# A change to a kernel

A Trainium2 kernel in Tile. Each change is traced through the code before it is run; then its result is given, and at the end why.

## The inputs

From the reference program:

~~~python
D_MODEL = 1024
BATCH = 1
SEQ = 512
DEPTH = 4
N_MIXERS = 3
D_FF = 4 * D_MODEL
Q_BLOCK = 128
ROPE_BASE = 10000.0
EPS = 1e-6
NEG_INF = -1e30
MLA_HEADS = 8
MLA_Q_RANK = 256
MLA_KV_RANK = 128
MLA_NOPE = 128
MLA_ROPE = 64
MLA_V = 128
SB_HEADS = 16
SB_HEAD_DIM = D_MODEL // SB_HEADS
RET_HEADS = 4
RET_KEY_DIM = D_MODEL // RET_HEADS
RET_VAL_DIM = 2 * D_MODEL // RET_HEADS
RET_CHUNK = 128
N_MLA_LAYERS = (DEPTH + 2) // 3
N_SB_LAYERS = (DEPTH + 1) // 3
N_RET_LAYERS = DEPTH // 3
DEPTH_2 = 1
HEAD_DIM = 64
ROPE_DIMS = HEAD_DIM // 4
ROPE_THETA = 500000.0
NORM_EPS = 1e-6
NEG_INF_2 = -1e30
NSA_HEADS = 8
NSA_KV_GROUPS = 2
NSA_Q_PER_KV = NSA_HEADS // NSA_KV_GROUPS
CMP_BLOCK = 32
CMP_STRIDE = 16
CMP_HIDDEN = 256
SLC_BLOCK = 64
SLC_TOPN = 16
FORCE_SCORE = 1e3
WIN = 512
NSA_QBLOCK = 64
DIL_PATTERNS = ((128, 1), (512, 4), (2048, 16))
DIL_GROUPS = len(DIL_PATTERNS)
DIL_HEADS_PER_GROUP = 4
DIL_WIDTH = DIL_HEADS_PER_GROUP * HEAD_DIM
DIL_BLOCK = 128
def setup_inputs(seed=0):
    out = dict(first_inputs(seed))
    for name, value in second_inputs(seed + 1).items():
        if name != "x":
            out[name + "_2"] = value
    return out
def setup_inputs(seed=0):
    import zlib
    import numpy as np
    out = dict(_drawn_inputs(seed))
    spreads = {}
    factors = {'mla_q_norm': 4.087,
     'ret_gn_g': 2.841,
     'norm1_g_2': 5.163,
     'nsa_q_norm_2': 8.0,
     'nsa_k_norm_2': 8.0,
     'cmp_pe_k_2': 8.0,
     'cmp_pe_v_2': 7.553,
     'dil_q_norm_2': 8.0,
     'dil_k_norm_2': 8.0,
     'norm2_g_2': 13.544}
    for name, (base, spread) in spreads.items():
        noise = np.random.default_rng([zlib.crc32(name.encode()), seed]).standard_normal(out[name].shape)
        drawn = base * np.exp(spread * noise) if base else spread * noise
        out[name] = __import__('jax').numpy.asarray(drawn.astype(out[name].dtype))
    for name, factor in factors.items():
        out[name] = (out[name] * factor).astype(out[name].dtype)
    return out
~~~

## The kernel

This version passes the check below. Parts that the changes do not touch are left out, as marked.

~~~python
import math
import numpy as np
import concourse.bass as bass
import concourse.tile as tile
from concourse import mybir
F32 = mybir.dt.float32
F32R = mybir.dt.float32r
BF = mybir.dt.bfloat16
I32 = mybir.dt.int32
U32 = mybir.dt.uint32
AF = mybir.ActivationFunctionType
OP = mybir.AluOpType
AX = mybir.AxisListType
PSUM = bass.MemoryType.PSUM
# ... lines 15 to 25 left out
def weave(*lists):
    items = []
    for li, l in enumerate(lists):
        for k, f in enumerate(l):
            items.append(((k + 0.5) / len(l), li, k, f))
    for it in sorted(items, key=lambda z: z[:3]):
        it[3]()
def along(*lists):
    items = []
    for li, l in enumerate(lists):
        total, at = sum(z[1] for z in l), 0.0
        for k, (f, n) in enumerate(l):
            items.append(((at + 0.5 * n) / total, li, k, f))
            at += n
    return [it[3] for it in sorted(items, key=lambda z: z[:3])]
class Net:
# ... lines 42 to 48 stand in the diff
        mm(out, l[0], r[1], start=False, stop=False)
        mm(out, l[1], r[0], start=False, stop=stop)
    def split(self, hi, lo, src, hi_eng="act", lo_eng="dve"):
        nc = self.nc
        if hi_eng == "act":
            nc.scalar.activation(hi, src, AF.Copy)
        else:
            nc.vector.tensor_copy(hi, src)
        if lo_eng == "dve":
            nc.vector.tensor_sub(lo, src, f32(hi))
        else:
            nc.gpsimd.tensor_sub(lo, src, f32(hi))
    def stage(self):
        self.sn += 1
        if self.wide and self.sn % 10 in (1, 4, 6, 9):
            return self.g.tile([128, 1024], F32, tag="mod", bufs=4, name="ug")
        if self.wide and self.sn % 10 in (2, 5, 8):
            return self.g.tile([128, 1024], F32, tag="y", bufs=4, name="uy")
        return self.g.tile([128, 1024], F32, tag="wst", bufs=3, name="wst")
    def wload(self, src, k, n, lo_eng="pool", x=None):
        nc = self.nc
        st = self.stage()
        nc.sync.dma_start(st[:, : k * n], src)
        if x is None:
            self.wn += 1
            x = self.wn % (3 + self.wxn) >= 3
        pool, bufs = (self.wx, self.wxn) if x and self.wxn else (self.g, 3)
        hi = pool.tile([128, 1024], F32R, tag="whi", bufs=bufs, name="whi")
        lo = pool.tile([128, 1024], F32R, tag="wlo", bufs=bufs, name="wlo")
        self.split(hi[:, : k * n], lo[:, : k * n], st[:, : k * n], "act", lo_eng)
        v = lambda t: t[:, : k * n].rearrange("p (k n) -> p k n", k=k)
        return v(hi), v(lo)
# ... lines 81 to 90 left out
        for _ in range(3):
# ... lines 92 to 98 left out
    def small(self, shape, tag, bufs=4, dt=F32):
        return self.g.tile(shape, dt, tag=tag, bufs=bufs, name=tag)
    def sumsq(self, src, acc, n=1024):
        j = self.g.tile([128, 512], BF, tag="junk", bufs=1, name="junk")
        self.nc.scalar.activation(j[:, :n], src, AF.Square, accum_out=acc)
    def ps(self):
        return self.pp.tile([128, 512], F32, tag="ps", bufs=2, name="ps")
    def tp(self):
        return self.pp.tile([128, 512], F32, tag="tp", bufs=2, name="tp")
    def row_bank(self):
        self.rn += 1
        return self.ps() if self.rn % 2 else self.tp()
    def acc(self):
        return self.pp.tile([128, 512], F32, tag="acc", bufs=4, name="acc")
    def transpose_into(self, src_blocks, hi, lo, bank=None):
        nc = self.nc
        p = self.acc() if bank is None else bank
        n = len(src_blocks)
        for j, s in enumerate(src_blocks):
            nc.tensor.transpose(p[:, j * 128 : (j + 1) * 128], s, self.ident)
        pv = p[:, : n * 128]
        if len(hi.shape) == 3:
            pv = pv.rearrange("p (n c) -> p n c", n=n)
        self.split(hi, lo, pv)
    def setup(self):
        nc, g, a = self.nc, self.g, self.a
        ident = g.tile([128, 128], F32, tag="ident", bufs=1, name="ident")
        nc.sync.dma_start(ident, a["ident"])
        self.ident = ident
# ... lines 128 to 131 left out
        m = g.tile([128, 1024], F32, tag="hnat", bufs=2, name="mtmp")[:, :256].rearrange("p (m c) -> p m c", m=2)
# ... lines 133 to 135 left out
        c = g.tile([128, 1024], F32, tag="hnat", bufs=2, name="c")[:, :8]
# ... lines 137 to 147 left out
    def rope_tables(self, col, signed):
        nc = self.nc
        cs = self.g.tile([128, 1024], F32, tag="mod", bufs=4, name="cs")
        cos, sin = cs[:, :512], cs[:, 512:]
        ia = self.g.tile([128, 1024], F32, tag="hnat", bufs=2, name="ia")
        kr = self.g.tile([128, 1024], F32, tag="hnat", bufs=2, name="kr")
# ... lines 154 to 158 left out
        for t, off, add in ((cos, 0.25, math.pi / 2), (sin, 0.0, 0.0)):
# ... lines 160 to 172 left out
        acc = g.tile([128, 1024], F32, tag="adacc", bufs=1, name="adacc")
        for k in range(8):
            st = g.tile([128, 1024], F32, tag="wst", bufs=3, name="wst")
# ... lines 176 to 180 left out
        b = g.tile([128, 1024], F32, tag="hnat", bufs=2, name="adb")
        nc.sync.dma_start(b, a["ada_b"][i, m : m + 1, :].to_broadcast([128, 1024]))
        out = g.tile([128, 1024], F32, tag="mod", bufs=4, name="mod")
        gi = {1: 0, 2: 1, 4: 2, 5: 3}.get(m)
        if gi is not None:
            ng = g.tile([128, 1024], F32, tag="ng", bufs=1, name="ng")
# ... lines 187 to 197 left out
    def new_hT(self):
        hi = self.g.tile([128, 8, 512], F32R, tag="hThi", bufs=1, name="hThi")
        lo = self.g.tile([128, 8, 512], F32R, tag="hTlo", bufs=1, name="hTlo")
        return hi, lo
    def pre_norm(self, t, A, B, hT, h=None, eng=("pool", "dve", "dve")):
# ... lines 203 to 206 left out
            h = self.g.tile([128, 1024], F32, tag="hnat", bufs=2, name="hnat")
# ... lines 208 to 212 left out
        sl = slice(t * 128, t * 128 + 128)
# ... lines 214 to 227 left out
    def mm_nat(self, lhs, unit, nk, evac, tail=8, lo_eng="pool", unit_k=2):
        nu = nk // unit_k
        nt = min(tail // unit_k, nu)
        for half in range(2):
# ... lines 232 to 250 left out
        with self.tc.tile_pool(name="ffn%d" % i, bufs=1) as p:
# ... lines 252 to 285 left out
                def lhs(k, t):
                    gh, gl = gs[c * FT + k]
                    sl = slice(t * 128, t * 128 + 128)
                    return gh[:, sl], gl[:, sl]
# ... lines 290 to 313 left out
        uv = self.g.tile([128, 1024], F32, tag="hnat", bufs=2, name="uv")
# ... lines 315 to 319 left out
    def pair(self, pool, tag, bufs, shape=(128, 512)):
        return (pool.tile(list(shape), F32R, tag=tag + "h", bufs=bufs, name=tag + "h"),
                pool.tile(list(shape), F32R, tag=tag + "l", bufs=bufs, name=tag + "l"))
    def mla(self, j, hT, done, mid):
        nc, a, tc = self.nc, self.a, self.tc
        scale = 192.0 ** -0.5
        with tc.tile_pool(name="mla%d" % j, bufs=1) as p:
            self.wx, self.wxn = p, 2
            cos, sin = self.rope_tables(0, True)
            gn = self.g.tile([128, 1024], F32, tag="ng", bufs=1, name="gn")
# ... lines 330 to 343 left out
                ln = self.g.tile([128, 1024], F32, tag="hnat", bufs=2, name="ln")
# ... lines 345 to 369 left out
            W, Q, KK, PE_, PR, PS = {}, {}, {}, {}, {}, {}
# ... lines 371 to 400 left out
            def rows(h):
                rs = slice(h % 2 * 64, h % 2 * 64 + 64)
                PS[h] = [None] * 4
                def row(t):
                    n = 128 * (t + 1)
                    m = max(n, 256)
                    sl = slice(t * 128, n)
                    qq, kk, qpe = Q[h], KK[h], PE_[h // 2]
                    ps = self.row_bank()
                    self.mm3(ps[:, :m], (qq[0][:, sl], qq[1][:, sl]), (kk[0][:, :m], kk[1][:, :m]), True, False)
                    self.mm3(ps[:, :m], (qpe[0][rs, sl], qpe[1][rs, sl]), (kpe[0][rs, :m], kpe[1][rs, :m]), False, False)
                    nc.tensor.matmul(ps[:, sl], self.identb, self.masks[:, 0], start=False, stop=True)
                    PS[h][t] = self.softmax_row(p, ps, t, scale)
                return [lambda t=t: row(t) for t in range(4)]
            def out(h):
                c0 = (h % 4) * 128
                v = V[h // 4]
                return self.attend(p, PS[h], lambda jj: (v[jj][:, 0, c0 : c0 + 128], v[jj][:, 1, c0 : c0 + 128]), oT[0][:, h], oT[1][:, h])
# ... lines 419 to 437 left out
            def lhs(k, t):
                sl = slice(t * 128, t * 128 + 128)
                return oT[0][:, k, sl], oT[1][:, k, sl]
            self.mm_nat(lhs, lambda half, u: a["mla_out"][j, half, u], 8, done)
            self.wx, self.wxn = None, 0
    def sb(self, j, hT, done, mid):
        nc, a, tc, g = self.nc, self.a, self.tc, self.g
        scale = 64.0 ** -0.5
        with tc.tile_pool(name="sb", bufs=1) as po:
            oTf = po.tile([128, 8, 512], F32, tag="oTf", bufs=1, name="oTf")
            with tc.tile_pool(name="sbi", bufs=1) as p:
# ... lines 449 to 451 left out
                V, QK, PS = {}, {}, {}
# ... lines 453 to 497 left out
                def out(h):
                    c0 = (h // 2 % 2) * 128
                    rs = slice(h % 2 * 64, h % 2 * 64 + 64)
                    v = V[h // 4]
                    return self.attend(p, PS[h], lambda jj: (v[jj // 2][:, jj % 2, 0, c0 : c0 + 128], v[jj // 2][:, jj % 2, 1, c0 : c0 + 128]),
                                       oTf[rs, h // 2], None, rs)
# ... lines 504 to 520 left out
        oT = [self.new_hT()]
# ... lines 522 to 526 left out
        def lhs(k, t):
            sl = slice(t * 128, t * 128 + 128)
            d = oT[k // 8]
            return d[0][:, k % 8, sl], d[1][:, k % 8, sl]
        self.mm_nat(lhs, unit, nk, done)
    def ret(self, j, hT, done, mid):
        nc, a, tc, g = self.nc, self.a, self.tc, self.g
        with tc.tile_pool(name="ret", bufs=1) as po:
            oTf = po.tile([128, 16, 512], F32, tag="oTf", bufs=1, name="oTf")
            cos, sin = self.rope_tables(1, False)
            with tc.tile_pool(name="reti", bufs=1) as p:
                GD, QK, V, SD, SG = {}, {}, {}, {}, {}
                def consts(h):
                    gd = g.tile([128, 1024], F32, tag="ng", bufs=1, name="gd")
# ... lines 541 to 552 left out
                        u = g.tile([128, 1024], F32, tag="hnat", bufs=2, name="u")
                        v = g.tile([128, 1024], F32, tag="hnat", bufs=2, name="v")
# ... lines 555 to 578 left out
                    def use(t, ps):
                        vt = g.tile([128, 2, 512], F32R, tag="y", bufs=4, name="v")
                        self.split(vt[:, 0], vt[:, 1], ps)
                        V[h][t] = vt
                    tokens(a["ret_vg"][j, 0, h], use)
                def gates(h):
                    SG[h] = [None] * 4
                    def use(t, ps):
                        s_ = p.tile([128, 512], F32, tag="sg", bufs=4, name="sg")
                        nc.scalar.activation(s_, ps, AF.Silu)
                        nc.gpsimd.tensor_mul(s_, s_, GD[h][0])
                        SG[h][t] = s_
# ... lines 591 to 601 left out
                        sf = g.tile([128, 1024], F32, tag="hnat", bufs=2, name="sf")
# ... lines 603 to 606 left out
                def out(h):
                    def tok(t):
                        ps = self.row_bank()
                        sd, v, sg = SD[h], V[h], SG[h][t]
# ... lines 611 to 617 left out
                    def tr(t):
                        sg = SG[h][t]
                        pt = self.acc()
# ... lines 621 to 635 left out
            with tc.tile_pool(name="reto", bufs=1) as p2:
                self.out_proj(oTf, 16, lambda half, u: a["ret_out"][j, half, u], done, p2)
    def softmax_row(self, p, ps, t, scale, gate=None):
# ... lines 639 to 647 left out
        nc.scalar.activation(e, ps, AF.Exp, bias=sm[:, 1:2], scale=scale, accum_out=sm[:, 2:3])
# ... lines 649 to 653 left out
    def attend(self, p, P, V, ohi, olo, rows=slice(0, 128), po=None, first=True, last=True):
        nc = self.nc
        st = {"po": po}
        pts = [None] * 4
        def tr(jj):
            n = 512 - 128 * jj
            if jj == 3:
                pt = self.pair(p, "pz", 1, (128, 256))
# ... lines 662 to 664 left out
            else:
                pt = self.pair(p, "pt", 2)
                pt = d = [z[:, :n] for z in pt]
            self.transpose_into([P[t][:, jj * 128 : (jj + 1) * 128] for t in range(jj, 4)], d[0], d[1])
            pts[jj] = pt
        def pv(jj):
            if st["po"] is None:
                st["po"] = [self.acc()]
            o = st["po"][0]
            self.mm3(o[:, min(jj, 2) * 128 :], V(jj), pts[jj], first and jj == 0, last and jj == 3)
        def fin():
            if last:
                o = st["po"][0][rows]
                if olo is None:
                    nc.scalar.activation(ohi, o, AF.Copy)
                else:
                    self.split(ohi, olo, o)
        return [lambda: tr(0), lambda: tr(1), lambda: (pv(0), tr(2)), lambda: (pv(1), tr(3)), lambda: pv(2), lambda: (pv(3), fin())]
    def bcast(self, src, n, tag="mod", bufs=4):
# ... lines 684 to 694 stand in the diff
        if np_ < 128:
            nc.vector.memset(ss, 64.0)
        nc.vector.reduce_sum(ss[:np_, :nh], V3(sq), axis=AX.X)
        r = self.rstd([ss[:, :nh]], nh, 64)[:np_]
        nc.vector.tensor_tensor(V3(nat), V3(ps), r[:, :, None].to_broadcast([np_, nh, 64]), op=OP.mult)
        nc.gpsimd.tensor_mul(nat, nat, gain)
        v = V3(nat)[:, :, 0:16]
        A = w[:np_, 512 : 512 + nh * 16].rearrange("p (h d) -> p h d", d=16)
        B = w[:np_, 640 : 640 + nh * 16].rearrange("p (h d) -> p h d", d=16)
        bc = lambda s, d: s[:, None, :].to_broadcast([np_, nh, d])
        nc.vector.tensor_tensor(A, v, bc(cs[:, 0:16], 16), op=OP.mult)
        nc.vector.tensor_tensor(B[:, :, 0:8], v[:, :, 8:16], bc(cs[:, 16:24], 8), op=OP.mult)
# ... lines 707 to 712 stand in the diff
            w = self.wload(units[u], ku, n)
            for kk in range(ku):
                k = u * ku + kk
# ... lines 716 to 790 stand in the diff
                rm = p.tile([128, 1], F32, tag="rm", bufs=1, name="rm")
                nc.sync.dma_start(rm, a["rowmask"])
                gq = self.bcast(a["q_gain"], 512)
# ... lines 794 to 811 stand in the diff
                    self.split(vt[:, 0], vt[:, 1], ps)
                    V.append(vt)
                gates = p.tile([128, 4, 24], F32, tag="gates", bufs=1, name="gates")
                for t, ps in enumerate(self.natural(lhs, a["nsa_g"], 8, 24)):
                    nc.scalar.activation(gates[:, t], ps[:, :24], AF.Sigmoid)
                gc = gates[:, 0].rearrange("p (h b) -> p h b", b=3)[:, :, 0]
                nc.vector.tensor_scalar(gc, gc, rm[:, 0:1], None, op0=OP.mult)
                PS, PO = {}, {}
                def small(h):
                    pr, g_ = h // 2, h // 4
                    rs = slice(h % 2 * 64, h % 2 * 64 + 64)
                    Pc = []
                    def row(t):
                        ps = self.row_bank()
                        sl = slice(t * 128, t * 128 + 128)
                        self.mm3(ps[:, :32], (qT[0][rs, pr, sl], qT[1][rs, pr, sl]), (kc[0][rs, g_], kc[1][rs, g_]), True, False)
                        nc.tensor.matmul(ps[:, :32], self.identb, cmb[:, t], start=False, stop=True)
                        e = p.tile([128, 32], F32, tag="Pc", bufs=8, name="Pc")
                        self.gated_row(e, ps[:, :32], scale, gates[:, t, 3 * h : 3 * h + 1])
                        Pc.append(e)
                    def use():
                        pt = self.acc()
                        for t in range(4):
                            nc.tensor.transpose(pt[:32, t * 128 : t * 128 + 128], Pc[t], self.ident)
                        pct = tuple(z[:32] for z in self.pair(p, "pt", 2))
                        self.split(pct[0], pct[1], pt[:32])
                        PO[h] = [self.acc()]
                        self.mm3(PO[h][0], (vc[0][:, g_], vc[1][:, g_]), pct, True, False)
                    return [lambda t=t: row(t) for t in range(4)], use
                def rows(h, br):
                    pr, kx = h // 2, 2 * br + h // 4
                    rs = slice(h % 2 * 64, h % 2 * 64 + 64)
                    PS[h, br] = [None] * 4
                    def row(t):
                        n = 128 * (t + 1)
                        m = max(n, 256)
                        sl = slice(t * 128, n)
                        ps = self.row_bank()
                        self.mm3(ps[:, :m], (qT[0][rs, pr, sl], qT[1][rs, pr, sl]), (kT[0][rs, kx, :m], kT[1][rs, kx, :m]), True, False)
                        nc.tensor.matmul(ps[:, sl], self.identb, self.masks[:, 0], start=False, stop=True)
                        PS[h, br][t] = self.softmax_row(p, ps, t, scale, gates[:, t, 3 * h + 1 + br : 3 * h + 2 + br])
                    return [lambda t=t: row(t) for t in range(4)]
                def out(h, br):
                    c0 = (2 * br + h // 4) * 128
                    rs = slice(h % 2 * 64, h % 2 * 64 + 64)
                    return self.attend(p, PS[h, br], lambda jj: (V[jj][:, 0, c0 : c0 + 128], V[jj][:, 1, c0 : c0 + 128]),
                                       oT[rs, h // 2], None, rs, PO[h], False, br == 1)
                uses = {}
                for s in range(17):
                    L = []
                    if s >= 1:
                        h, br = divmod(s - 1, 2)
                        if br == 0:
                            uses[h]()
                        L.append(out(h, br))
                    if s < 16:
                        h, br = divmod(s, 2)
                        L.append(rows(h, br))
# ... lines 870 to 877 stand in the diff
        with tc.tile_pool(name="dil", bufs=1) as p:
            rp = p.tile([128, 4, 32], F32, tag="rp", bufs=1, name="rp")
            nc.sync.dma_start(rp, a["rope2"][5:9].rearrange("t p c -> p t c"))
            mk = p.tile([128, 8, 128], BF, tag="mk", bufs=1, name="mk")
            m = self.g.tile([128, 1024], F32, tag="hnat", bufs=2, name="m")
# ... lines 883 to 902 stand in the diff
                PS = {}
                def rows(hh):
                    rs = slice(hh * 64, hh * 64 + 64)
                    PS[hh] = [None] * 4
                    def row(b):
                        sl = slice(b * 128, b * 128 + 128)
                        q = lambda x: (qT[0][rs, x, sl], qT[1][rs, x, sl])
                        ps = self.row_bank()
                        self.mm3(ps, q(0), (kT[0][rs, 0], kT[1][rs, 0]), True, False)
                        for c in range(4):
                            nc.tensor.matmul(ps[:, c * 128 : c * 128 + 128], self.identb, mk[:, b - c + 3], start=False, stop=c == 3)
                        p2 = self.row_bank()
                        for x in (1, 2):
                            o2 = p2[:, x * 128 - 128 : x * 128]
                            self.mm3(o2, q(x), (kT[0][rs, x, sl], kT[1][rs, x, sl]), True, False)
                            nc.tensor.matmul(o2, self.identb, self.masks[:, 0] if x == 1 else mk[:, 7], start=False, stop=True)
                        sm = p.tile([128, 8], F32, tag="smd", bufs=4, name="smd")
                        nc.vector.reduce_max(sm[:, 0:1], ps, axis=AX.X)
                        nc.vector.reduce_max(sm[:, 1:2], p2[:, :256], axis=AX.X)
# ... lines 922 to 926 left out
                        nc.vector.tensor_add(sm[:, 6:7], sm[:, 4:5], sm[:, 5:6])
                        nc.vector.reciprocal(sm[:, 7:8], sm[:, 6:7])
                        nc.gpsimd.tensor_scalar(e0, e0, sm[:, 7:8], None, op0=OP.mult)
# ... lines 930 to 936 stand in the diff
                        if c == 0:
                            st["po"] = self.acc()
                        pt = self.pair(p, "pt", 2)
                        self.transpose_into([PS[hh][b][0][:, c * 128 : c * 128 + 128] for b in range(4)], pt[0], pt[1])
                        st["pt", c] = pt
                    def near2(c):
                        self.mm3(st["po"], (V[c][:, 0, 0:128], V[c][:, 1, 0:128]), st["pt", c], c == 0, False)
                    def far(x):
                        pt = self.pair(p, "pt", 2)
                        self.transpose_into([PS[hh][b][1][:, x * 128 - 128 : x * 128] for b in range(4)], pt[0], pt[1])
                        st["pt", x + 3] = pt
                    def far2(x):
                        pt = st["pt", x + 3]
                        for b in range(4):
                            sl = slice(b * 128, b * 128 + 128)
                            self.mm3(st["po"][:, sl], (V[b][:, 0, x * 128 : x * 128 + 128], V[b][:, 1, x * 128 : x * 128 + 128]), (pt[0][:, sl], pt[1][:, sl]), False, x == 2 and b == 3)
                        if x == 2:
# ... lines 954 to 1007 stand in the diff
                    sl = slice(half * 512, half * 512 + 512)
                    nc.vector.tensor_add(self.x[t][:, sl], ps, self.x[t][:, sl])
                    if half == 1:
                        if t == 0:
                            st["hT"] = self.new_hT()
# ... lines 1013 to 1016 left out
                mlhs = lambda k, t: (mT[0][:, k, t * 128 : t * 128 + 128], mT[1][:, k, t * 128 : t * 128 + 128])
                self.mm_nat(mlhs, lambda half, u: a["w_o"][half, u], 8, done)
        return st["h"], st["hT"]
    def peer(self, hn, hT):
        nc, a, tc, g = self.nc, self.a, self.tc, self.g
        X, NT, N = 64, 128, 384
        self.wide = True
        with tc.tile_pool(name="peer", bufs=1) as p, tc.tile_pool(name="peerd", bufs=1, space=bass.MemoryType.DRAM) as pd:
# ... lines 1025 to 1038 left out
            Q = {}
# ... lines 1040 to 1044 left out
                q = g.tile([128, 2, 512], F32R, tag="hnat", bufs=2, name="q")
# ... lines 1046 to 1061 left out
            def decode(t):
                B4 = [128, 4, 16, 16]
                sc, ci = sc4[:, t], ci4[:, t]
# ... lines 1065 to 1084 left out
                def look(c, f):
                    hs = slice(4 * f, 4 * f + 4)
                    eq = g.tile(B4, F32, tag="ng" if f else "adacc", bufs=1, name="eq")
# ... lines 1088 to 1090 left out
                def fin():
                    fl = lambda z: z.rearrange("p h k -> p (h k)")
# ... lines 1093 to 1108 left out
            SG = {}
# ... lines 1110 to 1115 left out
                oh = g.tile([128, 2, 4, 128], F32, tag="hnat", bufs=2, name="oh")
# ... lines 1117 to 1133 left out
            HS, W = {}, {}
# ... lines 1135 to 1174 left out
            at = p.tile([128, 128], F32, tag="at", bufs=1, name="at")
# ... lines 1176 to 1219 left out
            for k, i in enumerate(seq):
                step = []
# ... lines 1222 to 1246 left out
    def run(self):
        nc, tc, a = self.nc, self.tc, self.a
        with tc.tile_pool(name="g", bufs=1) as g, tc.tile_pool(name="pp", bufs=1, space=PSUM) as pp:
# ... lines 1250 to 1307 left out
def _units(w, ku, nb):
    K, N = w.shape
    return np.ascontiguousarray(
        w.reshape(K // (128 * ku), ku, 128, N // nb, nb).transpose(3, 0, 2, 1, 4)
    ).reshape(N // nb, K // (128 * ku), 128, ku * nb)
def _halves_swapped(w, d):
    K, N = w.shape
    return w.reshape(K, N // d, 2, d // 2)[:, :, ::-1].reshape(K, N)
def second_layout(n, o):
    w = n["w_in_2"]
    row = lambda v: np.ascontiguousarray(v).reshape(1, -1)
    o["norm1_g"], o["norm2_g"] = row(n["norm1_g_2"]), row(n["norm2_g_2"])
    cuts = np.cumsum([0, 512] + [128] * 6 + [24, 2304, 2048])
# ... lines 1321 to 1327 stand in the diff
    o["q_gain"] = row(np.tile(n["nsa_q_norm_2"], 8))
    kn = n["nsa_k_norm_2"]
    o["k_gain"] = row(np.concatenate([kn[1], kn[1], kn[2], kn[2]]))
    o["kc_gain"] = row(np.tile(kn[0], 2))
    pe, w1, w2 = [], [], []
    for z in "kv":
        e = n["cmp_pe_%s_2" % z]
        pe.append(np.concatenate([e[:16].T, e[16:].T], axis=0))
        v = n["cmp_w1_%s_2" % z].reshape(2, 4, 4, 64, 256)
        w1.append(v.transpose(1, 0, 3, 2, 4).reshape(4, 128, 1024))
# ... lines 1338 to 1348 stand in the diff
    o["peer_u"], o["peer_v"] = n["peer_u_2"], n["peer_v_2"]
    o["peer_uT"] = n["peer_u_2"].reshape(128, 128, 8, 128).transpose(0, 3, 2, 1).reshape(128, 128, 1024)
    inv = np.float32(500000.0) ** (-(np.arange(8, dtype=np.float32) * np.float32(2.0) / np.float32(16)))
    def tab(pos):
        ang = (pos.astype(np.float32)[:, None] * inv[None, :].astype(np.float32)).astype(np.float64)
        c, s = np.cos(ang), np.sin(ang)
        return np.concatenate([c, c, -s, s], axis=1).astype(np.float32)
    p = np.arange(128)
    cmp_pos = np.minimum(16 * p + 31, 16 * 31 + 31)
    o["rope2"] = np.stack([tab(128 * t + p) for t in range(4)] + [tab(cmp_pos)] + [tab(4 * p + b) for b in range(4)])
    nn = np.arange(32)
    tok = np.arange(512).reshape(4, 128, 1)
    o["cmask"] = np.where((16 * nn + 31 <= tok) & (nn < 31), 0, NEG).astype(np.float32)
    o["rowmask"] = (p >= 31).astype(np.float32).reshape(128, 1)
# ... lines 1363 to 1367 left out
def layout(inp):
# ... lines 1369 to 1384 left out
        pe.append(np.stack([_units(np.concatenate([z, z], 1), 8, 128)[0, 0] for z in (kp, ks)]))
# ... lines 1386 to 1394 left out
    kv = n["mla_w_kv_up"].reshape(2, 128, 8, 2, 128)
# ... lines 1396 to 1430 left out
~~~

## The check

Each version is built for the chip and then run in the instruction-level simulator with its race detector on. The run must end, and the outputs must be finite and agree with the reference within bounds. A version can fail by a data race, a semaphore race, a deadlock, NaN or inf, wrong values, a read of memory that it has not written, or a refusal by the build. The simulator fills memory that was never written with NaN and refuses most reads of bytes that still belong to an earlier tile. Tile gives a tile its slot at its first write; tiles of one tag take their slots in the order in which the code first writes them, while other ready work may be reordered; a deadlock over slots is found when the kernel is built.

## Change 1, to the kernel above

~~~diff
--- before.py
+++ after.py
@@ -42,7 +42,7 @@
     def __init__(self, tc, a, out, upto=99):
         self.tc, self.nc, self.a, self.out, self.upto = tc, tc.nc, a, out, upto
         self.wx, self.wxn, self.wn, self.rn = None, 0, 0, 0
-        self.wide, self.sn = False, 0
+        self.wide, self.sn, self.nn = False, 0, 0
     def mm3(self, out, l, r, start, stop):
         mm = self.nc.tensor.matmul
         mm(out, l[0], r[0], start=start, stop=False)
@@ -684,11 +684,15 @@
         t = self.g.tile([128, 1024], F32, tag=tag, bufs=bufs, name="bc")
         self.nc.sync.dma_start(t[:, :n], src.to_broadcast([128, n]))
         return t[:, :n]
+    def scratch(self):
+        self.nn += 1
+        tag = ("hnat", "adacc", "hnat", "ng")[self.nn % 4]
+        return self.g.tile([128, 1024], F32, tag=tag, bufs=2 if tag == "hnat" else 1, name="nr")
     def norm_rope(self, ps, n, gain, cs, np_=128):
         nc = self.nc
         nh = n // 64
         V3 = lambda t: t.rearrange("p (h d) -> p h d", d=64)
-        w = self.g.tile([128, 1024], F32, tag="hnat", bufs=2, name="nr")
+        w = self.scratch()
         sq, nat = w[:np_, 512 : 512 + n], w[:np_, :n]
         nc.scalar.activation(sq, ps, AF.Square)
         ss = self.small([128, 8], "sm", 6)
@@ -707,6 +711,22 @@
         nc.vector.tensor_tensor(B[:, :, 8:16], v[:, :, 0:8], bc(cs[:, 24:32], 8), op=OP.mult)
         nc.vector.tensor_tensor(v, A, B, op=OP.add)
         return nat
+    def by_token(self, lhs, jobs):
+        steps, later = [], []
+        def step(units, use, t, st):
+            if t == 0:
+                st["w"] = [self.wload(units[u], 4, 256, ("pool", "dve")[u]) for u in range(2)]
+            ps = self.acc()
+            for k in range(8):
+                w = st["w"][k // 4]
+                self.mm3(ps[:, :256], lhs(k, t), (w[0][:, k % 4], w[1][:, k % 4]), k == 0, k == 7)
+            later.append(use(t, ps[:, :256]))
+            if len(later) > 2:
+                later.pop(0)()
+        for units, use in jobs:
+            st = {}
+            steps += [lambda units=units, use=use, t=t, st=st: step(units, use, t, st) for t in range(4)]
+        return steps + [lambda: later.pop(0)(), lambda: later.pop(0)()]
     def natural(self, lhs, units, ku, n):
         pv = [self.acc() for _ in range(4)]
         for u in range(8 // ku):
@@ -716,75 +736,84 @@
                 for t in range(4):
                     self.mm3(pv[t][:, :n], lhs(k, t), (w[0][:, kk], w[1][:, kk]), k == 0, k == 7)
         return pv
-    def compress(self, p, pout, z, hT, cs):
-        nc, a = self.nc, self.a
-        pe = p.tile([128, 16], F32, tag="pe", bufs=1, name="pe")
-        nc.sync.dma_start(pe, a["cmp_pe"][z])
-        X = p.tile([128, 16, 2, 31], F32, tag="X", bufs=1, name="X")
-        for g_ in range(2):
+    def compress(self, pout, z, hT, cs, res):
+        nc, a, g = self.nc, self.a, self.g
+        st = {}
+        fl = lambda t: t.rearrange("p b n -> p (b n)")
+        def grouped(g_):
+            if g_ == 0:
+                st["c"] = c = g.tile([128, 1024], F32, tag=("adacc", "ng")[z], bufs=1, name="c")
+                nc.sync.dma_start(c[:, :16], a["cmp_pe"][z])
+                st["X"] = g.tile([128, 1024], F32, tag="mod", bufs=4, name="X")[:, :992].rearrange("p (q g n) -> p q g n", q=16, g=2)
             w = self.wload(a["z_cmp"][z, g_], 8, 128)
-            ps = self.acc()
+            ps = self.ps()
             for k in range(8):
                 self.mm3(ps, (w[0][:, k], w[1][:, k]), (hT[0][:, k], hT[1][:, k]), k == 0, k == 7)
             v = ps.rearrange("p (n q) -> p q n", q=16)
             for hf in range(2):
                 r = slice(hf * 64, hf * 64 + 64)
-                nc.vector.tensor_tensor(X[r, :, g_, :], v[r, :, hf : hf + 31], pe[r, :, None].to_broadcast([64, 16, 31]), op=OP.add)
-        Xs = self.pair(p, "Xs", 1, (128, 16, 62))
-        self.split(Xs[0].rearrange("p q n -> p (q n)"), Xs[1].rearrange("p q n -> p (q n)"), X.rearrange("p q g n -> p (q g n)"))
-        ph = self.ps()
-        for u in range(4):
+                nc.vector.tensor_tensor(st["X"][r, :, g_, :], v[r, :, hf : hf + 31], st["c"][r, :16, None].to_broadcast([64, 16, 31]), op=OP.add)
+            if g_ == 1:
+                Xs = [g.tile([128, 1024], F32R, tag="y", bufs=4, name="Xs")[:, :992] for _ in range(2)]
+                self.split(Xs[0], Xs[1], st["X"].rearrange("p q g n -> p (q g n)"))
+                st["Xs"] = [x.rearrange("p (q n) -> p q n", q=16) for x in Xs]
+        def hidden(u):
+            if u == 0:
+                st["ph"] = self.ps()
+            Xs, ph = st["Xs"], st["ph"]
             w = self.wload(a["cmp_w1"][z, u], 4, 256)
             for kk in range(4):
                 q = 4 * u + kk
                 self.mm3(ph[:62, :256], (Xs[0][:, q], Xs[1][:, q]), (w[0][:, kk], w[1][:, kk]), q == 0, q == 15)
-        hid = p.tile([62, 256], F32, tag="hid", bufs=1, name="hid")
-        nc.scalar.activation(hid, ph[:62, :256], AF.Gelu_apprx_tanh)
-        pt = self.ps()
-        for b in range(2):
-            nc.tensor.transpose(pt[:, b * 62 : b * 62 + 62], hid[:, b * 128 : b * 128 + 128], self.ident[:62, :62])
-        hs = self.pair(p, "hs", 1, (128, 2, 62))
-        fl = lambda t: t.rearrange("p b n -> p (b n)")
-        self.split(fl(hs[0]), fl(hs[1]), pt[:, :124])
-        w2 = self.wload(a["cmp_w2"][z], 2, 64)
-        po = self.ps()
-        for g_ in range(2):
+            if u == 3:
+                st["hid"] = hid = st["c"][:62, 256:512]
+                nc.scalar.activation(hid, ph[:62, :256], AF.Gelu_apprx_tanh)
+        def turn():
+            pt = self.ps()
             for b in range(2):
-                s = slice(g_ * 31, g_ * 31 + 31)
-                self.mm3(po[:31, g_ * 64 : g_ * 64 + 64], (hs[0][:, b, s], hs[1][:, b, s]), (w2[0][:, b], w2[1][:, b]), b == 0, b == 1)
-        if z == 1:
-            out = self.pair(pout, "vc", 1, (32, 2, 128))
-            zs = p.tile([32, 2, 2, 64], F32, tag="zs", bufs=1, name="zs")
-            nc.vector.memset(zs, 0.0)
+                nc.tensor.transpose(pt[:, b * 62 : b * 62 + 62], st["hid"][:, b * 128 : b * 128 + 128], self.ident[:62, :62])
+            st["hs"] = hs = self.pair(pout, "hs", 1, (128, 2, 62))
+            self.split(fl(hs[0]), fl(hs[1]), pt[:, :124])
+        def second():
+            hs = st["hs"]
+            w2 = self.wload(a["cmp_w2"][z], 2, 64)
+            po = self.ps()
+            for g_ in range(2):
+                for b in range(2):
+                    s = slice(g_ * 31, g_ * 31 + 31)
+                    self.mm3(po[:31, g_ * 64 : g_ * 64 + 64], (hs[0][:, b, s], hs[1][:, b, s]), (w2[0][:, b], w2[1][:, b]), b == 0, b == 1)
+            dup = st["c"][:32, 512:768].rearrange("p (g d e) -> p g d e", g=2, d=2)
+            nc.vector.memset(dup, 0.0)
+            if z == 1:
+                for d in range(2):
+                    nc.scalar.activation(dup[:31, :, d], po[:31, :128].rearrange("p (g d) -> p g d", g=2), AF.Copy)
+                res[1] = out = self.pair(pout, "vc", 1, (32, 2, 128))
+                self.split(out[0], out[1], dup.rearrange("p g d e -> p g (d e)"))
+                return
+            gain = st["c"][:31, 768:896]
+            nc.sync.dma_start(gain, a["kc_gain"].to_broadcast([31, 128]))
+            nat = self.norm_rope(po[:31, :128], 128, gain, cs, 31)
             for d in range(2):
-                nc.scalar.activation(zs[:31, :, d], po[:31, :128].rearrange("p (g d) -> p g d", g=2), AF.Copy)
-            self.split(out[0], out[1], zs.rearrange("p g d e -> p g (d e)"))
-            return out
-        gain = p.tile([31, 128], F32, tag="kcg", bufs=1, name="kcg")
-        nc.sync.dma_start(gain, a["kc_gain"].to_broadcast([31, 128]))
-        nat = self.norm_rope(po[:31, :128], 128, gain, cs, 31)
-        dup = p.tile([32, 2, 2, 64], F32, tag="dupc", bufs=1, name="dupc")
-        nc.vector.memset(dup, 0.0)
-        for d in range(2):
-            nc.vector.tensor_copy(dup[:31, :, d], nat.rearrange("p (g d) -> p g d", g=2))
-        out = self.pair(pout, "kc", 1, (128, 2, 32))
-        pt = self.ps()
-        for g_ in range(2):
-            nc.tensor.transpose(pt[:, g_ * 32 : g_ * 32 + 32], dup[:, g_].rearrange("p d e -> p (d e)"), self.ident[:32, :32])
-        self.split(fl(out[0]), fl(out[1]), pt[:, :64])
-        return out
-    def nsa(self, hT, oT):
+                nc.vector.tensor_copy(dup[:31, :, d], nat.rearrange("p (g d) -> p g d", g=2))
+            st["dup"] = dup
+        def last():
+            if z == 1:
+                return
+            res[0] = out = self.pair(pout, "kc", 1, (128, 2, 32))
+            pt = self.ps()
+            for g_ in range(2):
+                nc.tensor.transpose(pt[:, g_ * 32 : g_ * 32 + 32], st["dup"][:, g_].rearrange("p d e -> p (d e)"), self.ident[:32, :32])
+            self.split(fl(out[0]), fl(out[1]), pt[:, :64])
+        return [lambda: grouped(0), lambda: grouped(1)], [lambda u=u: hidden(u) for u in range(4)] + [turn, second, last]
+    def nsa(self, hT, oT, fill):
         nc, a, tc, g = self.nc, self.a, self.tc, self.g
         scale = 0.125
         lhs = lambda k, t: (hT[0][:, k, t * 128 : t * 128 + 128], hT[1][:, k, t * 128 : t * 128 + 128])
         with tc.tile_pool(name="nsk", bufs=1) as pk:
             rp = pk.tile([128, 5, 32], F32, tag="rp", bufs=1, name="rp")
             nc.sync.dma_start(rp, a["rope2"][0:5].rearrange("t p c -> p t c"))
-            with tc.tile_pool(name="cmp", bufs=1) as pc:
-                kc = self.compress(pc, pk, 0, hT, rp[:31, 4])
-                vc = self.compress(pc, pk, 1, hT, None)
             with tc.tile_pool(name="nsa", bufs=1) as p:
-                cm = p.tile([128, 4, 32], F32, tag="cmf", bufs=1, name="cmf")
+                cm = self.scratch()[:, :128].rearrange("p (t c) -> p t c", t=4)
                 nc.sync.dma_start(cm, a["cmask"].rearrange("t p c -> p t c"))
                 cmb = p.tile([128, 4, 32], BF, tag="cmb", bufs=1, name="cmb")
                 nc.vector.tensor_copy(cmb, cm)
@@ -794,18 +823,31 @@
                 gk = self.bcast(a["k_gain"], 256)
                 qT = self.pair(p, "qT", 1, (128, 4, 512))
                 kT = self.pair(p, "kT", 1, (128, 4, 512))
-                for t, ps in enumerate(self.natural(lhs, a["nsa_q"], 2, 512)):
-                    nat = self.norm_rope(ps, 512, gq, rp[:, t])
-                    sl = slice(t * 128, t * 128 + 128)
-                    self.transpose_into([nat[:, b * 128 : b * 128 + 128] for b in range(4)], qT[0][:, :, sl], qT[1][:, :, sl])
-                for t, ps in enumerate(self.natural(lhs, a["nsa_k"], 4, 256)):
-                    nat = self.norm_rope(ps[:, :256], 256, gk, rp[:, t])
-                    dup = g.tile([128, 1024], F32, tag="hnat", bufs=2, name="dup")
+                def use_q(pp):
+                    def use(t, ps):
+                        nat = self.norm_rope(ps, 256, gq[:, pp * 256 : pp * 256 + 256], rp[:, t])
+                        sl = slice(t * 128, t * 128 + 128)
+                        bl = slice(2 * pp, 2 * pp + 2)
+                        return lambda: self.transpose_into([nat[:, b * 128 : b * 128 + 128] for b in range(2)], qT[0][:, bl, sl], qT[1][:, bl, sl], self.tp())
+                    return use
+                def use_k(t, ps):
+                    nat = self.norm_rope(ps, 256, gk, rp[:, t])
+                    dup = g.tile([128, 1024], F32, tag="mod", bufs=4, name="dup")
                     dv = dup[:, :512].rearrange("p (x d e) -> p x d e", x=4, d=2)
                     for d in range(2):
                         nc.gpsimd.tensor_copy(dv[:, :, d], nat.rearrange("p (x e) -> p x e", x=4))
                     sl = slice(t * 128, t * 128 + 128)
-                    self.transpose_into([dup[:, b * 128 : b * 128 + 128] for b in range(4)], kT[0][:, :, sl], kT[1][:, :, sl])
+                    return lambda: self.transpose_into([dup[:, b * 128 : b * 128 + 128] for b in range(4)], kT[0][:, :, sl], kT[1][:, :, sl], self.tp())
+                kv = {}
+                c0, c1 = (self.compress(pk, z, hT, rp[:31, 4], kv) for z in range(2))
+                st = self.by_token(lhs, [(a["nsa_q"][0], use_q(0)), (a["nsa_q"][1], use_q(1)), (a["nsa_k"], use_k)])
+                for f in st[:4]:
+                    f()
+                weave(st[4:], c0[0] + c1[0] + c0[1])
+                kc = kv[0]
+                for f in c1[1]:
+                    f()
+                vc = kv[1]
                 V = []
                 for ps in self.natural(lhs, a["nsa_v"], 2, 512):
                     vt = g.tile([128, 2, 512], F32R, tag="y", bufs=4, name="v")
@@ -870,8 +912,10 @@
                         if br == 0:
                             r, uses[h] = small(h)
                             L.append(r)
+                    if s % 2 == 0 and fill:
+                        L.append([fill.pop(0)])
                     weave(*L)
-    def dil(self, hT, oT):
+    def dil(self, hT, oT, fill):
         nc, a, tc, g = self.nc, self.a, self.tc, self.g
         scale = 0.125
         lhs = lambda k, b: (hT[0][:, k, b : 512 : 4], hT[1][:, k, b : 512 : 4])
@@ -883,20 +927,22 @@
             mv = m.rearrange("p (x c) -> p x c", x=8)
             nc.sync.dma_start(mv, a["dmask"].rearrange("x p c -> p x c"))
             nc.vector.tensor_copy(mk, mv)
-            gq = self.bcast(a["dq_gain"], 384)
-            gk = self.bcast(a["dk_gain"], 384)
+            gn = self.bcast(a["dqk_gain"], 768)
+            tail = []
             for pr in range(2):
-                T = []
-                for s, gain in ((0, gq), (1, gk)):
-                    d = self.pair(p, "t%d" % s, 1, (128, 3, 512))
-                    for b, ps in enumerate(self.natural(lhs, a["dil_qkv"][pr, s], 2, 384)):
-                        nat = self.norm_rope(ps[:, :384], 384, gain, rp[:, b])
+                T = self.pair(p, "t", 1, (128, 6, 512))
+                qT, kT = [z[:, 0:3] for z in T], [z[:, 3:6] for z in T]
+                def use_qk(x):
+                    def use(b, ps):
+                        nat = self.norm_rope(ps, 256, gn[:, x * 256 : x * 256 + 256], rp[:, b])
                         sl = slice(b * 128, b * 128 + 128)
-                        self.transpose_into([nat[:, x * 128 : x * 128 + 128] for x in range(3)], d[0][:, :, sl], d[1][:, :, sl])
-                    T.append(d)
-                qT, kT = T
+                        bl = slice(2 * x, 2 * x + 2)
+                        return lambda: self.transpose_into([nat[:, y * 128 : y * 128 + 128] for y in range(2)], T[0][:, bl, sl], T[1][:, bl, sl], self.tp())
+                    return use
+                steps = self.by_token(lhs, [(a["dil_qk"][pr, x], use_qk(x)) for x in range(3)])
+                weave(steps, *tail)
                 V = []
-                for ps in self.natural(lhs, a["dil_qkv"][pr, 2], 2, 384):
+                for ps in self.natural(lhs, a["dil_v"][pr], 2, 384):
                     vt = g.tile([128, 2, 512], F32R, tag="y", bufs=4, name="v")
                     self.split(vt[:, 0, :384], vt[:, 1, :384], ps[:, :384])
                     V.append(vt)
@@ -930,7 +976,7 @@
                         nc.gpsimd.tensor_scalar(e1, e1, sm[:, 7:8], None, op0=OP.mult)
                         PS[hh][b] = (e0, e1)
                     return [lambda b=b: row(b) for b in range(4)]
-                def out(hh):
+                def out(hh, pr=pr, V=V, PS=PS):
                     rs = slice(hh * 64, hh * 64 + 64)
                     st = {}
                     def near(c):
@@ -954,54 +1000,52 @@
                             nc.scalar.activation(oT[rs, pr].rearrange("p (i b) -> p b i", b=4), st["po"][rs].rearrange("p (b i) -> p b i", b=4), AF.Copy)
                     return [lambda: near(0), lambda: near(1), lambda: (near2(0), near(2)), lambda: (near2(1), near(3)), lambda: (near2(2), far(1)),
                             lambda: (near2(3), far(2)), lambda: far2(1), lambda: far2(2)]
-                weave(rows(0))
+                fl = [fill.pop(0) for _ in range(min(2, len(fill)))]
+                weave(rows(0), fl)
                 weave(out(0), rows(1))
-                weave(out(1))
+                tail = [out(1)]
+            weave(*tail, fill)
     def block2(self, hT):
         nc, a, tc, g = self.nc, self.a, self.tc, self.g
         lhs = lambda k, t: (hT[0][:, k, t * 128 : t * 128 + 128], hT[1][:, k, t * 128 : t * 128 + 128])
-        with tc.tile_pool(name="b2", bufs=1) as pb:
+        with tc.tile_pool(name="b2", bufs=1) as pb, tc.tile_pool(name="b2d", bufs=1, space=bass.MemoryType.DRAM) as pd:
+            Md = pd.tile([16, 128, 512], F32, tag="Md", bufs=1, name="Md")
             oTf = pb.tile([128, 6, 512], F32, tag="oTf", bufs=1, name="oTf")
-            self.nsa(hT, oTf[:, 0:4])
-            self.dil(hT, oTf[:, 4:6])
+            def gate(j):
+                w = self.wload(a["merge_g"][j], 8, 128)
+                ps = self.row_bank()
+                for k in range(8):
+                    self.mm3(ps, (w[0][:, k], w[1][:, k]), (hT[0][:, k], hT[1][:, k]), k == 0, k == 7)
+                s_ = pb.tile([128, 512], F32, tag="mgs", bufs=1, name="mgs")
+                nc.scalar.activation(s_, ps, AF.Copy)
+                nc.sync.dma_start(Md[j], s_)
+            fill = [lambda j=j: gate(j) for j in range(16)]
+            self.nsa(hT, oTf[:, 0:4], fill)
+            self.dil(hT, oTf[:, 4:6], fill)
             if self.upto == 9:
                 for t in range(4):
                     for k in range(6):
                         nc.sync.dma_start(self.out[t, :, k * 128 : k * 128 + 128], oTf[:, k, t * 128 : t * 128 + 128])
                 return
             with tc.tile_pool(name="mg", bufs=1) as p:
-                mf = [p.tile([128, 1024], F32, tag="mf%d" % t, bufs=1, name="mf") for t in range(4)]
                 oT = self.pair(p, "oS", 1, (128, 6, 512))
                 for k in range(6):
                     self.split(oT[0][:, k], oT[1][:, k], oTf[:, k])
-                for half in range(2):
-                    hs = slice(half * 512, half * 512 + 512)
+                mT = self.new_hT()
+                for j in range(8):
+                    w = self.wload(a["up"][j], 6, 128)
+                    m = []
                     for br, k0, nk in ((0, 0, 4), (1, 4, 2)):
-                        sg = []
-                        for ps in self.natural(lhs, a["merge_g"][br, half], 2, 512):
-                            s_ = p.tile([128, 512], F32, tag="sg", bufs=4, name="sg")
-                            nc.scalar.activation(s_, ps, AF.Sigmoid)
-                            sg.append(s_)
-                        pv = [self.acc() for _ in range(4)]
-                        for u in range(nk // 2):
-                            w = self.wload(a["up"][half, k0 // 2 + u], 2, 512)
-                            for kk in range(2):
-                                k = k0 + 2 * u + kk
-                                for t in range(4):
-                                    sl = slice(t * 128, t * 128 + 128)
-                                    self.mm3(pv[t], (oT[0][:, k, sl], oT[1][:, k, sl]), (w[0][:, kk], w[1][:, kk]), k == k0, k == k0 + nk - 1)
-                        for t in range(4):
-                            if br == 0:
-                                nc.vector.tensor_mul(mf[t][:, hs], pv[t], sg[t])
-                            else:
-                                nc.vector.tensor_mul(sg[t], pv[t], sg[t])
-                                nc.gpsimd.tensor_add(mf[t][:, hs], mf[t][:, hs], sg[t])
-                mT = self.new_hT()
-                for t in range(4):
-                    sl = slice(t * 128, t * 128 + 128)
-                    for q in range(2):
-                        self.transpose_into([mf[t][:, (4 * q + j) * 128 : (4 * q + j + 1) * 128] for j in range(4)],
-                                            mT[0][:, 4 * q : 4 * q + 4, sl], mT[1][:, 4 * q : 4 * q + 4, sl])
+                        sg = p.tile([128, 512], F32, tag="sg", bufs=4, name="sg")
+                        nc.sync.dma_start(sg, Md[br * 8 + j])
+                        nc.scalar.activation(sg, sg, AF.Sigmoid)
+                        ps = self.acc()
+                        for k in range(k0, k0 + nk):
+                            self.mm3(ps, (w[0][:, k], w[1][:, k]), (oT[0][:, k], oT[1][:, k]), k == k0, k == k0 + nk - 1)
+                        nc.vector.tensor_mul(sg, ps, sg)
+                        m.append(sg)
+                    nc.gpsimd.tensor_add(m[0], m[0], m[1])
+                    self.split(mT[0][:, j], mT[1][:, j], m[0])
                 st = {}
                 g2 = self.bcast(a["norm2_g"], 1024)
                 def done(t, half, ps):
@@ -1321,7 +1365,7 @@
     q, kc, vc, ks, vs, kw, vw, gt, dl, mg = (w[:, cuts[i] : cuts[i + 1]] for i in range(10))
     dup = lambda z: np.concatenate([z, z], axis=1)
     o["z_cmp"] = np.stack([np.stack([_units(dup(z[:, g * 64 : g * 64 + 64]), 8, 128)[0, 0] for g in range(2)]) for z in (kc, vc)])
-    o["nsa_q"] = _units(q, 2, 512)[0]
+    o["nsa_q"] = _units(q, 4, 256)
     o["nsa_k"] = _units(np.concatenate([ks, kw], 1), 4, 256)[0]
     o["nsa_v"] = _units(np.concatenate([dup(z[:, g * 64 : g * 64 + 64]) for z in (vs, vw) for g in range(2)], 1), 2, 512)[0]
     o["nsa_g"] = _units(gt, 8, 24)[0]
@@ -1338,11 +1382,12 @@
         w2.append(_units(n["cmp_w2_%s_2" % z], 2, 64)[0, 0])
     o["cmp_pe"], o["cmp_w1"], o["cmp_w2"] = np.stack(pe), np.stack(w1), np.stack(w2)
     d = dl.reshape(1024, 3, 3, 2, 128).transpose(3, 2, 0, 1, 4)
-    o["dil_qkv"] = np.stack([np.stack([_units(d[pr, s].reshape(1024, 384), 2, 384)[0] for s in range(3)]) for pr in range(2)])
-    o["dq_gain"] = row(np.repeat(n["dil_q_norm_2"], 2, axis=0))
-    o["dk_gain"] = row(np.repeat(n["dil_k_norm_2"], 2, axis=0))
-    o["merge_g"] = _units(mg, 2, 512).reshape(2, 2, 4, 128, 1024)
-    o["up"] = _units(np.concatenate([n["w_up_nsa_2"], n["w_up_dil_2"]], 0), 2, 512)
+    d = d.reshape(2, 3, 1024, 384)
+    o["dil_qk"] = np.stack([_units(np.concatenate([d[pr, 0], d[pr, 1]], axis=1), 4, 256) for pr in range(2)])
+    o["dil_v"] = np.stack([_units(d[pr, 2], 2, 384)[0] for pr in range(2)])
+    o["dqk_gain"] = row(np.concatenate([np.repeat(n["dil_%s_norm_2" % z], 2, axis=0) for z in "qk"]))
+    o["merge_g"] = _units(mg, 8, 128)[:, 0]
+    o["up"] = _units(np.concatenate([n["w_up_nsa_2"], n["w_up_dil_2"]], 0), 6, 128)[:, 0]
     o["w_o"] = _units(n["w_o_2"], 2, 512)
     o["peer_wq"] = _units(n["peer_wq_2"], 8, 128)[:, 0]
     o["subkeys"] = n["peer_subkeys_2"].transpose(0, 2, 1)
~~~

### Trace

1. The hunks, in order.
- `__init__`: counter `nn`.
- `scratch()`: rotates tags hnat, adacc, hnat, ng; `norm_rope` takes `w` from it.
- `by_token`: two weight units per job, one `acc` bank per step, consumer deferred through `later`.
- `compress`: split into steps; `c` in adacc (z=0) or ng (z=1), `X` in mod, `Xs` in y, banks from `ps`.
- `nsa`: `cm` from `scratch()`; q and k through `by_token`, `dup` in mod, transposes into `tp`; `weave(st[4:], c0[0] + c1[0] + c0[1])`; `fill` steps.
- `dil`: one gain `gn`, pair `T`, `tail` carried into the next `pr`.
- `block2`: gates staged through DRAM `Md`; feature-major merge.
- Layouts: `nsa_q`, `dil_qk`, `dil_v`, `dqk_gain`, `merge_g`, `up`.

2. The scratch counter. `nn` starts at 0 and the printed calls of `scratch()` are in `nsa` and `norm_rope`. `cm` takes nn=1 (adacc) and is last read by `tensor_copy(cmb, cm)`. The twelve `by_token` steps s0..s11 take nn=2..5 in `st[:4]`: s0 hnat, s1 ng, s2 hnat, s3 adacc. From s4 on the sequence repeats unless another `norm_rope` call falls between.

3. Life of `nat` in `by_token`. Step s writes its scratch in `use`, appends its lambda, and pops when the length exceeds 2. So the transposes of step s are issued at the end of step s+2. For q steps `nat` is read by those deferred transposes. For k steps `nat` is last read by the `gpsimd.tensor_copy` into `dup` in the same step. Taken alone, q steps hold three scratch tiles at most: s2 writes hnat while s0 (hnat) and s1 (ng) are live, which fits two hnat slots; s4 writes hnat after s2 popped s0. The rotation by itself closes.

4. The weave. `st[4:]` has 8 steps plus 2 pops, 10 items at (k+0.5)/10. The second list has 2+2+7 = 11 items at (k+0.5)/11: .045, .136, .227, .318, .409, .5, .591, .682, .773, .864, .955. Merged order:
g0(0) .045, s4 .05, g0(1) .136, s5 .15, g1(0) .227, s6 .25, g1(1) .318, s7 .35, hidden0 .409, s8 .45, hidden1 .5, s9 .55, hidden2 .591, s10 .65, hidden3 .682, s11 .75, turn .773, pop .85, second .864, pop .95, last .955.
The `norm_rope` of `second` comes after s11, so s4..s11 take nn=6..13: s4 hnat, s5 ng, s6 hnat, s7 adacc, s8 hnat, s9 ng, s10 hnat, s11 adacc.

5. Tag adacc, one slot. Does `c` of compress 0 share it with tiles needed during its life? `st["c"] = c = g.tile([128, 1024], F32, tag=("adacc", "ng")[z], bufs=1` is first written in g0(0) by `dma_start(c[:, :16], a["cmp_pe"][z])`. The previous holder is s3's scratch, read by transposes popped in s5. Those need only s3's `nat`, a `tp` bank and `qT`, so a reordering scheduler can free the slot. The next adacc tile in write order is s7's scratch. It gets the slot only when `c` is released. `c` is still written in hidden3 (`st["c"][:62, 256:512]`), in `second` (`dup`, `gain`) and read in `last` through `st["dup"]`. So s7's `activation(sq, ps, AF.Square)` waits for `last` of compress 0, fourteen items later in program order. That is a deadlock only if `last` depends on something behind s7.

6. The chain from `last` back. `last` reads `dup`, written in `second` from `nat = self.norm_rope(po[:31, :128], ...)`. That call takes nn=14, tag hnat. Earlier hnat tiles are s8 and s10, both k steps that release after their `dup` copies; in write order s10 comes first. s10's scratch needs s10's matmuls, `acc` bank, a free hnat slot (s6's, released by the pop in s8) and an `sm` slot. The small tile `ss = self.small([128, 8], "sm", 6)` is one tag, first written in program order: `ss` of s7, then s8, ..., s11, then the `ss` of `second`. The `ss` of s7 is first written by `reduce_sum(ss[:np_, :nh], V3(sq)` since np_ is 128, and that reads `sq` in s7's scratch, which has no slot. The `ss` of `second` is first written by `memset(ss, 64.0)` and must follow it in tag order. The cycle: s7 scratch waits for release of `c`; release of `c` waits for `last`; `last` waits for `second`'s `norm_rope`; its `ss` waits for s7's `ss`; that waits for s7's scratch.

7. A second path, through ng, independent of the first. s5's scratch holds ng until the pop in s7. `c` of compress 1 is written in g1(0) next. s9's scratch (ng) then waits for release of that `c`, whose last accesses are in `c1[1]`, issued after the whole weave. Its `hidden` steps take `ps` banks in tag order after `pt` of compress 0's `last`, which needs `second`'s `ss`, which follows s9's `ss` in tag order. s9's `ss` needs s9's scratch. This closes into a cycle as well.

8. A third check with `acc` and `tp` left aside: s11's scratch (adacc) follows s7's and is likewise blocked, and its `ss` also precedes that of `second`. No reordering of ready work breaks an order fixed within a tag.

9. Tag mod, four slots, briefly. `gq`, `gk`, `X` of z=0 and `X` of z=1 fill it. `X` tiles are released after their `split` in g0(1) and g1(1), `gq` after s7. The `dup` tiles of s8, s9, s10 need three slots beside `gk`; the third is the slot of `gq`, or of s8's `dup` after its pop. This fits, apart from the block at s7.

10. Tag y. Two `Xs` pairs take four slots; the `V` tiles follow `c1[1]`, after the last `Xs` read. In `dil`, `weave(steps, *tail)` finishes reading the old `V` before new `vt` tiles are written, and `out(hh, pr=pr, V=V, PS=PS)` binds the old lists. `out` reads neither `qT` nor `kT`, so the new `T` may take the single slot.

11. `Md`. Fill pops at s = 0, 2, ..., 16 in `nsa` give 9 gates, `dil` takes 2+2, and `weave(*tail, fill)` runs the last 3: 16 in all, each `Md[j]` written before `dma_start(sg, Md[br * 8 + j])`. `merge_g` blocks are 128 columns, so block `br * 8 + j` matches output features j of branch br. `up` units hold 6 × 128 = 768 columns, within the 1024 of a stage tile. `dil_qk` columns are q 384 then k 384, matching `T[:, 0:3]`, `T[:, 3:6]` and `dqk_gain`.

12. Weighing. The later hunks close. The slot cycles of steps 6 and 7 follow from the one-slot tags adacc and ng being held by the long-lived `c` tiles while `scratch()` hands out the same tags, with tag order on `sm` closing the loop. They hold on every schedule and a deadlock over slots is found at build time, before any value is computed. The SBUF total cannot be formed from the printed lines. The forecast is a deadlock reported by the build.

Verdict before the run: it deadlocks (chance of passing: 4 in 100).

### Result

The version deadlocked.

~~~text
DeadlockException: Deadlock detected!
Tile pzh_24055 (needed by I-24057, InstMemset from kernel.py::663) is waiting for a slot of tag 'pzh' (without tag= or offset=, a tile's tag is its name) of pool 'nsa' (bufs=1); all of that tag's slots are held by pzh_23905.
Tile pzl_24056 (needed by I-24058, InstMemset from kernel.py::663) is waiting for a slot of tag 'pzl' (without tag= or offset=, a tile's tag is its name) of pool 'nsa' (bufs=1); all of that tag's slots are held by pzl_23906.
Tile nr_22936 (needed by I-22937, InstActivation from kernel.py::697) is waiting for a slot of tag 'adacc' of pool 'g' (bufs=1); all of that tag's slots are held by c_22594.
Tile acc_23220 (needed by I-23221, InstMatmult from kernel.py::48) is waiting for a slot of tag 'acc' (without tag= or offset=, a tile's tag is its name) of pool 'pp' (bufs=4); all of that tag's slots are held by acc_22911, acc_22995, acc_23069, acc_23143.
Tile nr_23094 (needed by I-23095, InstActivation from kernel.py::697) is waiting for a slot of tag 'ng' of pool 'g' (bufs=1); all of that tag's slots are held by c_22785.
Tile nr_23313 (needed by I-23314, InstActivation from kernel.py::697) is waiting for a slot of tag 'hnat' of pool 'g' (bufs=2); all of that tag's slots are held by nr_23020, nr_23168.
Tile whi_23374 (needed by I-23376, InstActivation from kernel.py::54) is waiting for a slot of tag 'whi' (without tag= or offset=, a tile's tag is its name) of pool 'g' (bufs=3); all of that tag's slots are held by whi_22985, whi_22991, whi_23356.
Tile wst_23434 (needed by I-23435, InstDMACopy from kernel.py::71) is waiting for a slot of tag 'wst' (without tag= or offset=, a tile's tag is its name) of pool 'g' (bufs=3); all of that tag's slots are held by wst_23372, wst_23390, wst_23408.
If the tiles on a line above must be live at the same time, raise bufs= for their tag or give some of them another tag.
  line 1472, in kernel: with tile.TileContext(nc) as tc:
~~~

## Trying a fix

Steps 6 and 7 found both cycles. `nr_22936` is the `adacc` scratch of s7, held off by `c_22594`; `nr_23094` is the `ng` scratch of s9, held off by `c_22785`. A repair must keep both `c` regions out of the tags that `scratch()` rotates; the `mod` tile of `X` has 32 spare columns and is dead after its split.

~~~diff
--- before.py
+++ after.py
@@ -743,7 +743,7 @@
         def grouped(g_):
             if g_ == 0:
-                st["c"] = c = g.tile([128, 1024], F32, tag=("adacc", "ng")[z], bufs=1, name="c")
-                nc.sync.dma_start(c[:, :16], a["cmp_pe"][z])
-                st["X"] = g.tile([128, 1024], F32, tag="mod", bufs=4, name="X")[:, :992].rearrange("p (q g n) -> p q g n", q=16, g=2)
+                st["c"] = c = g.tile([128, 1024], F32, tag="mod", bufs=4, name="X")
+                nc.sync.dma_start(c[:, 992:1008], a["cmp_pe"][z])
+                st["X"] = c[:, :992].rearrange("p (q g n) -> p q g n", q=16, g=2)
             w = self.wload(a["z_cmp"][z, g_], 8, 128)
             ps = self.ps()
@@ -753,5 +753,5 @@
             for hf in range(2):
                 r = slice(hf * 64, hf * 64 + 64)
-                nc.vector.tensor_tensor(st["X"][r, :, g_, :], v[r, :, hf : hf + 31], st["c"][r, :16, None].to_broadcast([64, 16, 31]), op=OP.add)
+                nc.vector.tensor_tensor(st["X"][r, :, g_, :], v[r, :, hf : hf + 31], st["c"][r, 992:1008, None].to_broadcast([64, 16, 31]), op=OP.add)
             if g_ == 1:
                 Xs = [g.tile([128, 1024], F32R, tag="y", bufs=4, name="Xs")[:, :992] for _ in range(2)]
~~~

`adacc` and `ng` now carry only scratch tiles, each freed by a deferred transpose or a `dup` copy. `hid`, `dup` and `gain` overwrite `X` only after its split, and no space is added. The risk moves to `mod`: `gk` and both `X` tiles stay, so the four k-step `dup` tiles share the slot of `gq`; each needs only the previous one's transposes, so it closes. A second hidden slot fault or a numeric one later in the change weighs most. Chance of passing: 77 in 100.

The patched version passed the check.

The run confirms that the patched version builds and passes, with both one-slot tags mended at once; it was not run on a chip. The patch cures the slot cycles and keeps the change's weave. It gives up the early release of the `X` tiles, so the k-step `dup` tiles have fewer `mod` slots to overlap in.

Four wordings need correction. "A repair must keep both `c` regions out of the tags" is too strong: `scratch()` could avoid those tags instead. "`adacc` and `ng` now carry only scratch tiles" holds within this weave; `adacc` also serves the tile named `adacc`, and `ng` serves `gn` and `gd`. Not each of them is "freed by a deferred transpose or a `dup` copy": `cm` is freed by `tensor_copy(cmb, cm)`. "Each needs only the previous one's transposes" misses the first `dup`, which waits for the last read of `gq` in s7.

## Why change 1 failed

The rule is the check's: a slot is given at the first write, and tiles of one tag are first written in code order. A short-lived tile of a one-slot tag therefore cannot pass a long-lived one that was written before it, and reordering other ready work does not help when the long-lived tile's last use is itself ordered behind the short-lived one through a second tag.

Before the change, `norm_rope` used hnat alone and `compress` had its own pool, closed before the loops that call `norm_rope` for q and k.

On a chip. The build stops while the instructions are being ordered, so no program exists and nothing reaches a chip.

The trace in hindsight. Steps 5 to 7 decided it, and the message bears out both holders.

Step 3's "issued at the end of step s+2" fails for s10 and s11, whose transposes the two final pops issue; nothing turns on it. Step 5 miscounts in "fourteen items later": `last` is thirteen items after s7 in the merged order. Step 6 is incomplete in "Earlier hnat tiles are s8 and s10, both k steps that release after their `dup` copies". Neither reaches those copies: both wait on `ss` order behind s7, and the message shows both hnat slots held, likely by them, with nr_23313 waiting.

Steps 2 and 6 rested on left-out lines: no earlier `norm_rope` call, and any `sm` use inside `rstd`. The message names slot waits, not the `sm` link. Step 9 let both `X` tiles go after their split; the patched version keeps them longer and still passes, so `mod` had room for that.

To carry over. When a change weaves a multi-step job with a loop that rotates scratch through pool tags, list for each `bufs=1` tag the tiles in write order. Check that no short-lived tile falls between the first write and the last use of a long-lived one whose remaining steps wait for it, by data or by another tag's order. A tag with more slots needs the same check for the case where all its slots are held.
